# A change to a kernel

A Trainium2 kernel in Tile. Each change is traced through the code before it is run; then its result is given, and at the end why.

## The inputs

From the reference program:

~~~python
D_MODEL = 1024
BATCH = 1
SEQ = 1024
DEPTH = 1
DEC_BATCH = 8
DEC_SEQ = 16
PAST_LEN = 1024
CHUNK = 64
Q_BLOCK = 128
HG_HEADS = 4
HG_DK = 128
HG_DV = 128
MLA_HEADS = 4
MLA_NOPE = 128
MLA_ROPE = 64
MLA_V = 128
Q_LORA = 384
KV_LORA = 256
ROPE_THETA = 10000.0
MLA_SCALE = (MLA_NOPE + MLA_ROPE) ** -0.5
MIX_WIDTH = HG_HEADS * HG_DV + MLA_HEADS * MLA_V
IN_WIDTH = 2 * HG_HEADS * HG_DK + 2 * HG_HEADS * HG_DV + Q_LORA + KV_LORA + MLA_ROPE
D_FF = 2816
CONV_W = 3
EPS = 1e-6
kernel_name = 'hymba_hgrn2_mla_convglu_adaln_stream_step'
_drawn_inputs = setup_inputs
def setup_inputs(seed: int = 0) -> dict:
    key = jax.random.key(seed)
    ks = jax.random.split(key, 26)
    D = D_MODEL
    L = DEPTH
    def nrm(k, shape, scale):
        return jax.random.normal(k, shape, jnp.float32) * scale
    return {
        'x_prompt': nrm(ks[0], (BATCH, SEQ, D), 1.0),
        'x_sample': nrm(ks[1], (DEC_BATCH, DEC_SEQ, D), 1.0),
        'c_prompt': nrm(ks[2], (BATCH, D), 1.0),
        'c_sample': nrm(ks[3], (DEC_BATCH, D), 1.0),
        'cache_kv_latent': nrm(ks[4], (L, DEC_BATCH, PAST_LEN, KV_LORA), 1.0),
        'cache_k_rope': nrm(ks[5], (L, DEC_BATCH, PAST_LEN, MLA_ROPE), 1.0),
        'state_hgrn': nrm(ks[6], (L, DEC_BATCH, HG_HEADS, HG_DK, HG_DV), 0.5),
        'state_ffn_conv': nrm(ks[7], (L, DEC_BATCH, CONV_W - 1, D_FF), 1.0),
        'w_ada': nrm(ks[8], (L, D, 6 * D), 0.5 * D ** -0.5),
        'b_ada': nrm(ks[9], (L, 6 * D), 0.01),
        'norm_mix_gain': 1.0 + nrm(ks[10], (L, D), 0.02),
        'w_in': nrm(ks[11], (L, D, IN_WIDTH), D ** -0.5),
        'hg_lb_logits': nrm(ks[12], (L + 1, HG_HEADS * HG_DK), 0.1),
        'hg_norm_gain': 1.0 + nrm(ks[13], (L, HG_DV), 0.02),
        'mla_q_norm_gain': 1.0 + nrm(ks[14], (L, Q_LORA), 0.02),
        'mla_kv_norm_gain': 1.0 + nrm(ks[15], (L, KV_LORA), 0.02),
        'w_uq': nrm(ks[16], (L, Q_LORA, MLA_HEADS * (MLA_NOPE + MLA_ROPE)), Q_LORA ** -0.5),
        'w_uk': nrm(ks[17], (L, KV_LORA, MLA_HEADS, MLA_NOPE), KV_LORA ** -0.5),
        'w_uv': nrm(ks[18], (L, KV_LORA, MLA_HEADS, MLA_V), KV_LORA ** -0.5),
        'w_out': nrm(ks[19], (L, MIX_WIDTH, D), MIX_WIDTH ** -0.5),
        'norm_ffn_gain': 1.0 + nrm(ks[20], (L, D), 0.02),
        'w_up': nrm(ks[21], (L, D, 2 * D_FF), D ** -0.5),
        'conv_w': nrm(ks[22], (L, CONV_W, D_FF), CONV_W ** -0.5),
        'conv_b': nrm(ks[23], (L, D_FF), 0.01),
        'w_down': nrm(ks[24], (L, D_FF, D), D_FF ** -0.5),
        'final_norm_gain': 1.0 + nrm(ks[25], (D,), 0.02),
    }
def setup_inputs(seed=0):
    import zlib
    import numpy as np
    out = dict(_drawn_inputs(seed))
    spreads = {}
    factors = {'cache_kv_latent': 5.074,
     'cache_k_rope': 8.0,
     'norm_mix_gain': 2.996,
     'hg_norm_gain': 8.0,
     'mla_q_norm_gain': 8.0,
     'mla_kv_norm_gain': 3.011,
     'w_uq': 2.827,
     'w_uk': 3.138,
     'norm_ffn_gain': 8.876,
     'conv_b': 37.322,
     'final_norm_gain': 7.757}
    for name, (base, spread) in spreads.items():
        noise = np.random.default_rng([zlib.crc32(name.encode()), seed]).standard_normal(out[name].shape)
        drawn = base * np.exp(spread * noise) if base else spread * noise
        out[name] = __import__('jax').numpy.asarray(drawn.astype(out[name].dtype))
    for name, factor in factors.items():
        out[name] = (out[name] * factor).astype(out[name].dtype)
    return out
~~~

## The kernel

This version passes the check below. Parts that the changes do not touch are left out, as marked.

~~~python
import math
from contextlib import ExitStack
from itertools import chain
import numpy as np
import concourse.bacc as bacc
import concourse.bass as bass
import concourse.tile as tile
from concourse import mybir
from concourse.bass_utils import run_bass_kernel_spmd
F32 = mybir.dt.float32
F32R = mybir.dt.float32r
U8 = mybir.dt.uint8
AF = mybir.ActivationFunctionType
ALU = mybir.AluOpType
AX = mybir.AxisListType
P = 128
DM = 1024
SEQ = 1024
NB = 8
DS = 16
NSMP = NB * DS
T = SEQ + NSMP
PAST = 1024
HH = 4
QL = 384
KVL = 256
ROPE = 64
DFF = 2816
NFF = DFF // P
EPS = 1e-6
SCALE = (128 + 64) ** -0.5
HSCALE = 128 ** -0.5
KT = DM // P
TG = 384
NTG = 3
NT = T // P
HALF = T // 4
EXT = 2 + SEQ + NB * (DS + 2)
CV = EXT - 2
NEG = -3.0e38
SH1, SC1, G1, SH2, SC2, G2 = range(6)
ADA_BLOCKS = (
    [((SC1, i), (SH1, i)) for i in range(8)]
    + [((G1, 2 * i), (G1, 2 * i + 1)) for i in range(4)]
    + [((SC2, i), (SH2, i)) for i in range(8)]
    + [((G2, 2 * i), (G2, 2 * i + 1)) for i in range(4)]
)
V_BADA = 0
V_GMIX = 48
V_GFFN = 56
V_GFIN = 64
V_QG = 72
V_KVG = 75
V_HGG = 77
V_LB = 78
V_CW = 86
V_CB = 152
NV = 174
FB11, FB22, FB21, FT1, FT2, FT3, FT4 = range(7)
LEVELS = (0, 1, 2, 4, 8, 16)
def _masks():
    m = np.zeros((P, len(LEVELS), 32), np.float32)
    s = np.arange(P) % 32
    t = np.arange(32)
    for i, h in enumerate(LEVELS):
        if h == 0:
            ok = s[:, None] == t[None, :]
        else:
            ok = (
                (s[:, None] // (2 * h) == t[None, :] // (2 * h))
                & ((s[:, None] // h) % 2 == 0)
                & ((t[None, :] // h) % 2 == 1)
            )
        m[:, i] = ok
    return m
def _rope_tables():
    half = ROPE // 2
    inv = (10000.0 ** (-np.arange(half) / half)).astype(np.float32)
    pos = np.concatenate([np.arange(SEQ), np.tile(PAST + np.arange(DS), NB)]).astype(np.float32)
    ang = (pos[None, :] * inv[:, None]).astype(np.float32)
    cos = np.cos(ang.astype(np.float64)).astype(np.float32)
    sin = np.sin(ang.astype(np.float64)).astype(np.float32)
    return np.tile(cos, (4, 1)), np.concatenate([-sin, sin, -sin, sin], 0)
def layout(i):
    f = np.float32
    g = {k: np.asarray(v) for k, v in i.items()}
    c = np.ascontiguousarray
    x = np.concatenate([g["x_prompt"].reshape(SEQ, DM), g["x_sample"].reshape(NSMP, DM)], 0)
    r = {"x": c(x.T.reshape(KT, P, T))}
    cc = np.zeros((32, DM), f)
# ... lines 91 to 98 left out
    def unit(a):
        return a.reshape(a.shape[0] // P, P, a.shape[1]).transpose(1, 0, 2)
    def cols(a, o, n=P):
        return unit(a[:, o:o + n])
# ... lines 103 to 128 left out
    def ch(a):
        return a.reshape(-1, P).T
# ... lines 131 to 146 left out
OUTS = {
# ... lines 148 to 172 left out
class Layer:
    def __init__(self, tc, I, O, ctx):
        self.tc, self.nc, self.I, self.O = tc, tc.nc, I, O
        e = ctx.enter_context
        self.cp = e(tc.tile_pool(name="cp", bufs=1))
        self.pp = e(tc.tile_pool(name="pp", bufs=1, space=bass.MemoryType.PSUM))
        self.dp = e(tc.tile_pool(name="dp", bufs=1, space=bass.MemoryType.DRAM))
        self.wp = e(tc.tile_pool(name="wp", bufs=1))
        self.up = e(tc.tile_pool(name="up", bufs=1))
        self.n = 0
        self.slabs = {}
        self.bg, self.slow = [], []
    def name(self, s):
        self.n += 1
        return f"{s}{self.n}"
    def u(self, shape=(P, T), dt=F32, s="u"):
        return self.up.tile(list(shape), dt, tag="u", bufs=24, name=self.name(s))
    def b(self, shape=(P, T), dt=F32, s="b"):
        return self.up.tile(list(shape), dt, tag="b", bufs=12, name=self.name(s))
    def s(self, shape, dt=F32):
        return self.up.tile(list(shape), dt, tag="s", bufs=6, name=self.name("s"))
    def t(self, n=1, k="t"):
        return self.up.tile([P, n], F32, tag="t", bufs=12, name=self.name(k))
    def ps(self, tag="mm"):
        return self.pp.tile([P, 512], F32, tag=tag, bufs=4, name=self.name(tag))
    def w(self, shape, dt=F32):
        return self.wp.tile(list(shape), dt, tag="w", bufs=7, name=self.name("w"))
    def slab(self, kind, i, dt):
        if (kind, i, dt) not in self.slabs:
            self.slabs.pop((kind, i, F32 if dt == F32R else F32R), None)
            n = self.name(kind)
            if kind == "W":
                t = self.wp.tile([P, DM], dt, tag="w", bufs=7, name=n)
            else:
                t = self.up.tile([P, T if kind == "U" else EXT], dt, tag=kind.lower(), bufs=24 if kind == "U" else 12, name=n)
            self.slabs[kind, i, dt] = t
        return self.slabs[kind, i, dt]
    def U(self, i, n=T):
        return self.slab("U", i, F32R)[:, :n]
    def B(self, i, n=T, dt=F32):
        return self.slab("B", i, dt)[:, :n]
    def W(self, i, dt=F32R, n=DM):
        return self.slab("W", i, dt)[:, :n]
    def const(self, shape, dt=F32):
        return self.cp.tile(list(shape), dt, name=self.name("c"))
    def step(self, n):
        for _ in range(n):
            self.advance(self.bg)
        for _ in range(2):
            self.advance(self.slow)
    def advance(self, gens):
        for g in list(gens):
            if next(g, self) is self:
                gens.remove(g)
    def drain(self, gens=None):
        while gens or (gens is None and self.bg):
            self.advance(gens or self.bg)
    def wload(self, src, shape, eng=None, new=None):
        nc = self.nc
        w = new or self.w
        raw, hi, lo = w(shape), w(shape, F32R), w(shape, F32R)
# ... lines 234 to 242 left out
        return hi, lo
    def split(self, hi, lo, raw):
        self.nc.scalar.copy(hi, raw)
        self.nc.vector.tensor_sub(lo, raw, hi.bitcast(F32))
    def mm3(self, out, w, x, start, stop):
        mm = self.nc.tensor.matmul
        mm(out, lhsT=w[0], rhs=x[0], start=start, stop=False)
        mm(out, lhsT=w[0], rhs=x[1], start=False, stop=False)
        mm(out, lhsT=w[1], rhs=x[0], start=False, stop=stop)
    def rstd(self, r, v, l):
        nc = self.nc
        nc.scalar.activation(l, v, AF.Ln)
        nc.scalar.activation(r, l, AF.Exp, scale=-0.5)
        nc.vector.tensor_mul(l, r, r)
        nc.vector.scalar_tensor_tensor(l, v, -0.5, l, op0=ALU.mult, op1=ALU.mult)
        nc.vector.scalar_tensor_tensor(r, l, 1.5, r, op0=ALU.add, op1=ALU.mult)
    def ms(self, v, sq, n, tag="bg"):
        nc = self.nc
        w = sq.shape[-1]
        for o in range(0, w, 512):
            m = min(512, w - o)
            p = self.ps(tag)
            nc.tensor.matmul(p[:, :m], lhsT=self.ones, rhs=sq[:, o:o + m], start=True, stop=True)
            nc.vector.tensor_scalar(v[:, o:o + m], p[:, :m], 1.0 / n, EPS, op0=ALU.mult, op1=ALU.add)
    def explog(self):
        self.tc.keep_in_program_order(self.nc.scalar.preload_act_table_set("natural_log_exp_and_others"))
    def constants(self):
        nc, I = self.nc, self.I
        self.vec = self.const([P, NV])
        cst = self.const([P, 2 * P + 24])
        self.ident, self.ones = cst[:, :P], cst[:, P:2 * P]
        self.sel, self.of4, self.of2 = cst[:, 2 * P:2 * P + 18], cst[:, 2 * P + 18:2 * P + 22], cst[:, 2 * P + 22:]
        self.msk = self.const([P, len(LEVELS), 32], U8)
        self.mod = self.const([P, 6, KT, 9])
# ... lines 277 to 284 left out
        self.xs = [self.b(s="x") for _ in range(KT)]
# ... lines 286 to 290 left out
    def prepare(self):
        nc, I = self.nc, self.I
# ... lines 293 to 300 left out
        V = self.vec
# ... lines 302 to 316 left out
    def masks(self):
        mf = self.s([P, len(LEVELS), 32])
        self.nc.sync.dma_start(mf, self.I["msk"])
        self.nc.vector.tensor_copy(self.msk, mf)
    def ada_load(self, b, new=None):
        w = [(new or self.u)([P, 4, 256], s="wa") for _ in range(2)]
        for i in range(2):
            self.nc.sync.dma_start(w[i], self.I["w_ada"][b, :, 4 * i:4 * i + 4])
        return w
    def ada_mm(self, part, sc, w, first, last):
        for half in range(2):
            for j in range(4):
                self.nc.tensor.matmul(
                    part[32 * j:32 * j + 32, :256], lhsT=sc[:, 4 * half + j], rhs=w[half][:, j],
                    start=first and half == 0, stop=last and half == 1, tile_position=(0, 32 * j),
                )
    def ada_out(self, part, bs):
        nc = self.nc
        n = len(bs)
# ... lines 336 to 338 left out
        res = self.ps("bg")
# ... lines 340 to 352 left out
    def ada(self, b, w):
        part = self.ps("bg")
        self.ada_mm(part, self.sc[0], w, True, True)
        yield from self.ada_out(part, (b,))
    def ada_rest(self):
        for b in range(8, 24, 2):
            part = None
            for i in range(2):
                w = self.ada_load(b + i, self.b)
                yield
                part = part or self.ps("bg")
                self.ada_mm(part, self.sc[i], w, i == 0, i == 1)
            yield from self.ada_out(part, (b, b + 1))
    def smod(self, m, i):
        return self.mod[:, m, i, 1:9].unsqueeze(2).to_broadcast([P, NB, DS])
    def modulate(self, t, kt, sc, sh, lo, hi):
        nc = self.nc
        n = min(hi, SEQ) - lo
        if n > 0:
            nc.scalar.activation(t[:, :n], t[:, :n], AF.Identity, bias=self.mod[:, sh, kt, 0:1], scale=self.mod[:, sc, kt, 0:1])
        if hi > SEQ:
            v = t[:, n:].rearrange("p (b t) -> p b t", t=DS)
            nc.vector.tensor_mul(v, v, self.smod(sc, kt))
            nc.vector.tensor_add(v, v, self.smod(sh, kt))
    def front(self):
        nc, I = self.nc, self.I
        cs = [slice(TG * g, TG * g + TG) for g in range(NTG)]
        xs = self.xs
        h = self.h = [(self.u(dt=F32R, s="hh"), self.u(dt=F32R, s="hl")) for _ in range(KT)]
        r = {}
        def load(g):
            for kt in range(KT):
                nc.sync.dma_start(xs[kt][:, cs[g]], I["x"][kt, :, cs[g]])
        def weight(src, shape, new):
            raw, hi, lo = [f(shape, t) for f, t in zip(new, (F32, F32R, F32R))]
            nc.sync.dma_start(raw, src)
            def convert(eng, between=None):
                nc.scalar.copy(hi, raw)
                if between:
                    between()
                eng.tensor_sub(lo, raw, hi.bitcast(F32))
            return (hi, lo), convert
        def stats(g):
            c = cs[g]
            p = self.ps("bg")
# ... lines 398 to 416 left out
        def prep(kt, g):
            lo, hi = TG * g, min(TG * g + TG, SEQ)
            x, sc, sh = xs[kt], self.mod[:, SC1, kt, 0:1], self.mod[:, SH1, kt, 0:1]
            c = slice(lo, hi)
            nc.vector.scalar_tensor_tensor(x[:, c], x[:, c], sc, r[g][:, :hi - lo], op0=ALU.mult, op1=ALU.mult)
            nc.scalar.activation(h[kt][0][:, c], x[:, c], AF.Identity, bias=sh)
            nc.vector.scalar_tensor_tensor(h[kt][1][:, c], x[:, c], sh, h[kt][0][:, c].bitcast(F32), op0=ALU.add, op1=ALU.subtract)
            if hi < TG * g + TG:
                c = slice(SEQ, T)
                nc.vector.tensor_mul(x[:, c], x[:, c], r[g][:, hi - lo:])
                self.modulate(x[:, c], kt, SC1, SH1, SEQ, T)
                self.split(h[kt][0][:, c], h[kt][1][:, c], x[:, c])
        w, u = self.w, self.u
        W, wa = [], []
        banks = []
        def mult_u(i, kt, g, bank=None):
            w, b = W[i][0], bank or banks[i]
            self.mm3(b[:, :TG], (w[0][:, kt], w[1][:, kt]), (h[kt][0][:, cs[g]], h[kt][1][:, cs[g]]), kt == 0, kt == KT - 1)
        def mult_v(kt, j, bank):
            c = slice(P * j, P * j + P)
            w = W[3 + kt // 4][0]
            self.mm3(bank[:, :256], (h[kt][0][:, c], h[kt][1][:, c]), (w[0][:, kt % 4], w[1][:, kt % 4]), kt == 0, kt == KT - 1)
        def unit_w(j):
            W.append(weight(I["w_in"][j], [P, KT, P], (w, w, w)))
        def half_w(i, new):
            W.append(weight(I["w_hi"][0, :, 4 * i:4 * i + 4], [P, 4, 256], new))
# ... lines 443 to 458 left out
            banks += [self.ps("mm") for _ in range(4)] + [self.ps("bg") for _ in range(2)]
# ... lines 460 to 471 left out
                def us():
                    for i in range(2 if kt < 1 else 3):
                        for k in range(0 if i == 2 and kt == 1 else kt, kt + 1):
                            mult_u(i, k, 0)
                def vs_(n):
                    for k in range(0 if n == 2 else n, n + 1):
                        for j in range(3):
                            mult_v(k, j, banks[3 + j])
# ... lines 480 to 496 left out
        def out_u(i, g, bank):
            if i == 2:
                nc.scalar.mul(outs[i][:, cs[g]], bank[:, :TG], HSCALE)
            else:
                nc.scalar.copy(outs[i][:, cs[g]], bank[:, :TG])
        def out_v(j, bank):
            for i in range(2):
                nc.scalar.copy(vs[i][:, j], bank[:, P * i:P * i + P])
# ... lines 505 to 509 left out
            b = [self.ps("mm") for _ in range(3)]
# ... lines 511 to 523 left out
                p = self.ps("mm")
# ... lines 525 to 528 left out
    def fill(self):
        while self.queue and len(self.ahead) < 2:
            self.ahead.append(self.wload(*self.queue.pop(0)))
    def next_weight(self):
        self.fill()
        w = self.ahead.pop(0)
        self.fill()
        return w
    def unit(self, j, scale=None, steps=4, new=None):
        nc = self.nc
        w = self.next_weight()
# ... lines 540 to 551 left out
        return o
    def vpair(self, pr, steps=3):
        nc = self.nc
        ws = [self.next_weight() for _ in range(2)]
# ... lines 556 to 568 left out
    def hgrn(self, hd, hf, hg, hq, v):
        nc, I = self.nc, self.I
# ... lines 571 to 585 left out
        A = self.s([P, NT, 32])
        AF_ = self.b([P, NT, P], s="AF")
        nc.gpsimd.memset(AF_, 0.0)
        for li, h in enumerate(LEVELS + (32,)):
# ... lines 590 to 592 left out
            else:
                X = self.b(s="X")
                def vw(a, i):
                    return a[:, :ns].rearrange("p (n two h) -> p n two h", two=2, h=h)[:, :, i]
# ... lines 597 to 612 left out
            pb = self.ps("bg")
# ... lines 614 to 635 left out
        X = self.b([P, 8, 2, 64], s="X")
        def half(a, i):
            return a[:, :SEQ].rearrange("p (j c t) -> p j c t", c=2, t=64)[:, :, i]
# ... lines 639 to 649 left out
        pb = self.ps("bg")
# ... lines 651 to 661 left out
            pb = self.ps("bg")
# ... lines 663 to 666 left out
        S = self.b([P, 8, P], s="S")
        for o in range(0, 8, 4):
            pb = self.ps("bg")
# ... lines 670 to 683 left out
        pu = [self.ps("bg") for _ in range(2)]
# ... lines 685 to 691 left out
        pb = self.ps("bg")
# ... lines 693 to 699 left out
        ot, sq = self.b(s="ot"), self.b(s="sq")
# ... lines 701 to 703 left out
            pb = self.ps("bg")
# ... lines 705 to 720 left out
            p = self.ps("bg")[:, :TG]
# ... lines 722 to 729 left out
    def phase_b(self):
        self.mix = [self.dp.tile([P, T], F32, name=self.name("mix")) for _ in range(8)]
# ... lines 732 to 749 left out
        acc, sq = self.b(s="acc"), self.b(s="sq")
# ... lines 751 to 778 left out
    def latent_q(self, cq):
        yield from self.normed(cq, V_QG, QL)
        for t in cq:
            hi, lo = self.u(dt=F32R, s="cqh"), self.u(dt=F32R, s="cql")
            self.split(hi, lo, t)
            self.cqs.append((hi, lo))
            yield
    def latent_kv(self, lat):
        nc = self.nc
        yield from self.normed(lat, V_KVG, KVL)
        for j, t in enumerate(lat):
            nc.scalar.dma_start(self.O["lat_o"][j], t)
            hi, lo = self.b([P, SEQ], F32R, s="lh"), self.b([P, SEQ], F32R, s="ll")
            self.split(hi, lo, t[:, :SEQ])
            nc.gpsimd.tensor_copy(self.lat_s[:, j], t[:, SEQ:])
            self.lats.append((hi, lo))
            yield
    def rope_k(self, kp):
        nc = self.nc
        yield from self.rope(kp, self.b)
        nc.scalar.dma_start(self.O["kpe_o"], kp[:ROPE])
        self.kph, self.kpl = self.b([P, SEQ], F32R, s="kh"), self.b([P, SEQ], F32R, s="kl")
        self.split(self.kph, self.kpl, kp[:, :SEQ])
        nc.scalar.copy(self.kp_s, kp[:, SEQ:])
        yield
# ... lines 804 to 821 left out
        nc, I, V = self.nc, self.I, self.vec
# ... lines 823 to 832 left out
        lat.append(self.unit(15, steps=2, new=self.b))
        lat.append(self.unit(16, steps=2, new=self.b))
# ... lines 835 to 842 left out
        order = (4, 0, 1, 2, 3, 5)
# ... lines 844 to 886 left out
    def keys(self, pr):
        nc = self.nc
        K = []
# ... lines 890 to 901 left out
        V = []
# ... lines 903 to 917 left out
        for p, _ in pieces:
# ... lines 919 to 936 left out
        nc, mm = self.nc, self.nc.tensor.matmul
# ... lines 938 to 966 left out
            pb = self.ps("bg")
# ... lines 968 to 981 left out
        po = self.ps("bg")
# ... lines 983 to 994 left out
    def sample_mla(self):
        nc, I, mm = self.nc, self.I, self.nc.tensor.matmul
# ... lines 997 to 1000 left out
            p = self.ps("bg")
# ... lines 1002 to 1006 left out
        p = self.ps("bg")
# ... lines 1008 to 1010 left out
        for pr in range(NB // 2):
# ... lines 1012 to 1041 left out
            pb = self.ps("bg")
# ... lines 1043 to 1046 left out
                ps.append(self.ps("bg"))
# ... lines 1048 to 1068 left out
            PT = self.u([P, NT, P], s="PT")
            for o in range(0, NT, 4):
                m = min(4, NT - o)
                pb = self.ps("bg")
# ... lines 1073 to 1077 left out
            po = self.ps("bg")
# ... lines 1079 to 1085 left out
            pb = self.ps("bg")
# ... lines 1087 to 1094 left out
        pb = self.ps("bg")
# ... lines 1096 to 1103 left out
    def phase_c(self):
# ... lines 1105 to 1107 left out
        for pr in range(2):
            K, V = self.keys(pr)
# ... lines 1110 to 1123 left out
        self.values(soft[0], soft[1], self.weights_t(soft[1], soft[2]), soft[3])
    def sumsq(self, acc, x, first, eng=None):
        nc = self.nc
        eng = eng or nc.gpsimd
        if first:
            nc.scalar.activation(acc, x, AF.Square)
        else:
            sq = self.s([P, TG])
            nc.scalar.activation(sq, x, AF.Square)
            eng.tensor_add(acc, acc, sq)
    def out_weights(self):
        nc = self.nc
        while self.queue and not self.ahead:
            i = self.n_out % 2
            self.n_out += 1
            raw, hi, lo = [a.rearrange("p (k n) -> p k n", n=P) for a in (self.W(5 + i, F32), self.W(2 * i), self.W(2 * i + 1))]
            nc.sync.dma_start(raw, self.I["w_out"][self.queue.pop(0)])
            with self.tc.high_priority():
                nc.scalar.copy(hi, raw)
                nc.vector.tensor_sub(lo[:, :7], raw[:, :7], hi[:, :7].bitcast(F32))
                nc.gpsimd.tensor_sub(lo[:, 7:], raw[:, 7:], hi[:, 7:].bitcast(F32))
            self.ahead.append((hi, lo))
    def mixed(self, hf, ms):
        nc = self.nc
        n = 2 * HALF
        for k in range(0, KT, 2):
            raw, hi, lo = self.u([P, 2, n], s="mr"), self.u([P, 2, n], F32R, s="mh"), self.u([P, 2, n], F32R, s="ml")
            for i in range(2):
                nc.sync.dma_start(raw[:, i], self.mix[k + i][:, n * hf:n * hf + n])
            self.split(hi, lo, raw)
            ms += [(hi[:, i], lo[:, i]) for i in range(2)]
            yield
    def x2_slab(self, hf, k):
        if hf == 1 and k > 1:
            if k not in self.x2_more:
                self.x2_more[k] = self.u([P, 2, 2 * HALF], s="x2")
            return self.x2_more[k]
        return self.B((4, 6)[hf] + k).rearrange("p (two n) -> p two n", two=2)
    def proj_out(self, hf, ms, steps):
        nc = self.nc
        n = 2 * HALF
        base = n * hf
        st = self.B((10, 8)[hf]).rearrange("p (two n) -> p two n", two=2)
        acc, sq = st[:, 0], st[:, 1]
        self.x2_more, kept = {}, self.kept
        order = ((0, 1, 2, 3, 4, 5, 6, 7), (6, 7, 0, 1, 2, 3, 4, 5))[hf]
        for i, d in enumerate(order):
            x2 = self.x2_slab(hf, d % 4)[:, d // 4]
            nc.sync.dma_start(x2, self.I["x"][d, :, base:base + n])
            if hf and i < 2:
                w = kept[i]
            else:
                w = self.ahead.pop(0)
            if i < KT - 1 if hf == 0 else i:
                self.out_weights()
            self.kept = self.kept[-1:] + [w]
            for c in (slice(0, HALF), slice(HALF, n)):
                p = self.ps()
                for k in range(KT):
                    self.mm3(p[:, :HALF], (w[0][:, k], w[1][:, k]), [a[:, c] for a in ms[k]], k == 0, k == KT - 1)
                self.residual(x2[:, c], p, d, base + c.start, G1)
                self.step(steps)
            nc.scalar.dma_start(self.x2d[d][:, base:base + n], x2)
            nc.scalar.activation(sq if i else acc, x2, AF.Square)
            if i:
                nc.vector.tensor_add(acc, acc, sq)
        return acc
    def form_slabs(self, hf):
        if hf == 0:
            s = [self.U(i) for i in range(14)]
        else:
            s = [self.U(i) for i in range(14, 20)] + [self.B(i, T, F32R) for i in range(4, 8)] + [self.U(i) for i in range(20, 24)]
        s = [a.rearrange("p (k n) -> p k n", n=HALF) for a in s]
        order = (FB11, FB21, FB22, FT1, FT2, FT4, FT3)
        return {f: (s[2 * i], s[2 * i + 1]) for i, f in enumerate(order)}
    def norm2(self, hf, acc, forms):
        nc = self.nc
        n = 2 * HALF
        base = n * hf
        rv = self.B((11, 3)[hf]).rearrange("p (two n) -> p two n", two=2)
        r, v = rv[:, 0], rv[:, 1]
        for i in range(2):
            c = slice(HALF * i, HALF * i + HALF)
            p = self.ps("bg")[:, :HALF]
            nc.tensor.matmul(p, lhsT=self.ones, rhs=acc[:, c], start=True, stop=True)
            nc.vector.tensor_scalar(v[:, c], p, 1.0 / DM, EPS, op0=ALU.mult, op1=ALU.add)
        yield
        self.rstd(r, v, acc if hf == 0 else self.B(2, n))
        yield
        xs = [self.x2_slab(hf, k) for k in range(4)]
        forms.update(self.form_slabs(hf))
        if hf == 0:
            bs = [self.B(i).rearrange("p (k n) -> p k n", n=HALF) for i in range(4)]
        else:
            bs = [self.B(2).rearrange("p (k n) -> p k n", n=HALF)] + [self.u([P, 4, HALF], s="nb") for _ in range(3)]
        b12, b11, b22, b21 = bs
        for k in (2, 3, 0, 1):
            x = xs[k]
            nc.vector.tensor_mul(x, x, r.unsqueeze(1).to_broadcast([P, 2, n]))
            for i, outs in enumerate(((b12, b11), (b22, b21))):
                d = k + 4 * i
                for c, o in enumerate(outs):
                    lo = base + HALF * c
                    m = max(0, min(HALF, SEQ - lo))
                    nc.scalar.activation(o[:, k, :m], x[:, i, HALF * c:HALF * c + m], AF.Identity, bias=self.mod[:, SH2, d, 0:1], scale=self.mod[:, SC2, d, 0:1])
                    if m < HALF:
                        y, z = [a.rearrange("p (b t) -> p b t", t=DS) for a in (x[:, i, HALF * c + m:HALF * c + HALF], o[:, k, m:])]
                        nc.gpsimd.tensor_mul(z, y, self.smod(SC2, d))
                        nc.gpsimd.tensor_add(z, z, self.smod(SH2, d))
            yield
        def split(f, x):
            self.split(*forms[f], x)
        split(FB11, b11)
        yield
        split(FB21, b21)
        yield
        nc.vector.tensor_sub(b11, b12, b11)
        split(FB22, b22)
        yield
        nc.vector.tensor_sub(b12, b22, b12)
        nc.vector.tensor_sub(b22, b22, b11)
        split(FT1, b11)
        yield
        split(FT2, b22)
        nc.vector.tensor_sub(b21, b21, b22)
        yield
        split(FT4, b21)
        yield
        split(FT3, b12)
        yield
    def residual(self, x2, p, d, lo, m):
        nc = self.nc
        n = x2.shape[-1]
        k = min(n, SEQ - lo)
        nc.vector.scalar_tensor_tensor(x2[:, :k], p[:, :k], self.mod[:, m, d, 0:1], x2[:, :k], op0=ALU.mult, op1=ALU.add)
        if k < n:
            t = self.tmp()
            nc.vector.tensor_mul(t.rearrange("p (b t) -> p b t", t=DS), p[:, k:n].rearrange("p (b t) -> p b t", t=DS), self.smod(m, d))
            (nc.gpsimd if m == G1 else nc.vector).tensor_add(x2[:, k:], x2[:, k:], t)
    def phase_d(self):
        self.x2d = [self.dp.tile([P, T], F32, name=self.name("x2d")) for _ in range(KT)]
        self.forms = {}, {}
        ms0, ms1 = [], []
        self.drain([self.mixed(0, ms0)])
        self.bg = [chain(*self.bg, self.mixed(1, ms1))]
        acc0 = self.proj_out(0, ms0, 2)
        self.drain()
        self.drain(self.slow) if self.slow else None
        self.bg.append(self.norm2(0, acc0, self.forms[0]))
        for _ in range(6):
            self.advance(self.bg)
        acc1 = self.proj_out(1, ms1, 1)
        self.drain()
        self.prep = self.prepare_up(0)
        self.pieces = [next(self.prep) for _ in range(7)]
        self.drain([self.norm2(1, acc1, self.forms[1])])
    def prepare_up(self, j):
        nc, I = self.nc, self.I
        a, v = [self.B(i, DM).rearrange("p (k n) -> p k n", n=P) for i in (10, 11)]
        nc.sync.dma_start(a, I["w_up"][j, 0])
        nc.sync.dma_start(v, I["w_up"][j, 1])
        yield
        def form(i, x):
            t = self.W(i).rearrange("p (two k n) -> p two k n", two=2, n=P)
            self.split(t[:, 0], t[:, 1], x)
            return t[:, 0], t[:, 1]
        hi, lo = [self.W(i).rearrange("p (k n) -> p k n", n=P) for i in (0, 1)]
        self.split(hi, lo, a)
        yield [(hi[:, :4], lo[:, :4]), (hi[:, 4:], lo[:, 4:])]
        s1 = self.slab("B", 9, F32)[:, T // 2:T // 2 + 512].rearrange("p (k n) -> p k n", n=P)
        nc.vector.tensor_add(s1, v[:, :4], v[:, 4:])
        nc.vector.tensor_sub(v[:, :4], a[:, :4], v[:, :4])
        nc.vector.tensor_sub(a[:, :4], s1, a[:, :4])
        yield form(2, a[:, :4])
        yield form(3, s1)
        yield form(4, v[:, :4])
        yield form(5, v[:, 4:])
        nc.vector.tensor_sub(a[:, 4:], a[:, 4:], a[:, :4])
        yield form(6, a[:, 4:])
    def tmp(self):
        return self.s([P, P])
    def ffn(self):
        nc = self.nc
        self.gd = [self.dp.tile([P, T], F32, name=self.name("gd")) for _ in range(NFF)]
        sin, sout = self.s([P, NFF, NB, 2]), self.s([P, NFF, 9, 2])
        nc.sync.dma_start(sin, self.I["st_c"])
        for j in range(NFF):
            self.up_pair(j, sin, sout)
        nc.scalar.dma_start(self.O["cv_o"], sout)
        self.down()
    def up_pair(self, j, sin, sout):
        nc, V = self.nc, self.vec
        e = self.slab("B", (1, 3)[j % 2], F32)
        c, v = self.slab("B", 2, F32), self.B(0 if j < NFF - 1 else 1)
        nc.gpsimd.memset(e[:, :2], 0.0)
        nc.gpsimd.tensor_copy(self.seqs(e, 2)[:, :, :2], sin[:, j])
        (_, (a11, a12), s2, s1, s3, a22, s4) = self.pieces
        nxt = self.prepare_up(j + 1) if j + 1 < NFF else iter(())
        self.pieces = [next(nxt, None)]
        X, Y, W = {}, {}, {}
        p1, u3 = [self.slab("B", i, F32)[:, :T // 2].rearrange("p (h n) -> p h n", h=2) for i in (8, 9)]
        u2 = self.slab("B", 8, F32)[:, T // 2:T].rearrange("p (h n) -> p h n", h=2)
        def mult(acc, w, f, h, start, stop):
            hi, lo = self.forms[h][f]
            out = acc[h][:, :HALF]
            for k in range(4):
                for i, (l, x) in enumerate(((w[0], hi), (w[0], lo), (w[1], hi))):
                    nc.tensor.matmul(out, lhsT=l[:, k], rhs=x[:, k], start=start and k == 0 and i == 0, stop=stop and k == 3 and i == 2, skip_group_check=True)
        def snap(t, h):
            nc.scalar.copy(t[:, h], X[h][:, :HALF])
        def put_a(s, acc, h, i):
            lo = 2 * HALF * h + HALF * i
            hi = min(lo + HALF, SEQ)
            nc.vector.tensor_add(e[:, 2 + lo:2 + hi], s[:, h, :hi - lo], acc[h][:, :hi - lo])
            if hi - lo < HALF:
                x, y = [q.rearrange("p (b t) -> p b t", t=DS) for q in (s[:, h, hi - lo:], acc[h][:, hi - lo:HALF])]
                nc.vector.tensor_add(self.seqs(e, 2)[:, :, 2:], x, y)
        def do_p1(h):
            X[h] = self.ps("mm")
            mult(X, a11, FB11, h, True, True)
            snap(p1, h)
        def do_p2(h):
            Y[h] = self.ps("bg")
            mult(Y, a12, FB21, h, True, True)
            put_a(p1, Y, h, 1)
        def do_p6(h):
            mult(X, s2, FT2, h, False, True)
            snap(u2, h)
        def do_p5(h):
            W[h] = self.ps("bg")
            mult(W, s1, FT1, h, True, True)
        def do_p7(h):
            mult(X, s3, FT3, h, False, True)
            snap(u3, h)
            o = 2 * HALF * h
            nc.vector.tensor_add(v[:, o:o + HALF], u3[:, h], W[h][:, :HALF])
        def do_p4(h):
            mult(X, a22, FT4, h, False, True)
            o = 2 * HALF * h + HALF
            nc.scalar.copy(v[:, o:o + HALF], X[h][:, :HALF])
        def do_p3(h):
            mult(W, s4, FB22, h, False, True)
            put_a(u2, W, h, 0)
        steps = (do_p1, do_p2, do_p6, do_p5, do_p7, do_p4, do_p3)
        def more():
            self.pieces.append(next(nxt, None))
        if j in (0, NFF - 1):
            for h in range(2):
                for f in steps:
                    f(h)
            for _ in range(5):
                more()
        else:
            for i, f in enumerate(steps):
                for h in range(2):
                    f(h)
                if i >= 2:
                    more()
        nc.gpsimd.tensor_copy(sout[:, j, :NB], e[:, SEQ:SEQ + 18 * 8].rearrange("p (n c) -> p n c", c=18)[:, :, :2])
        nc.gpsimd.tensor_copy(sout[:, j, NB], e[:, EXT - 2:])
        w = [V[:, V_CW + NFF * i + j:V_CW + NFF * i + j + 1] for i in range(3)]
        nc.scalar.activation(c[:, :CV], e[:, :CV], AF.Identity, bias=V[:, V_CB + j:V_CB + j + 1], scale=w[0])
        for i in (1, 2):
            nc.vector.scalar_tensor_tensor(c[:, :CV], e[:, i:i + CV], w[i], c[:, :CV], op0=ALU.mult, op1=ALU.add)
        nc.scalar.activation(c[:, :CV], c[:, :CV], AF.Gelu)
        nc.vector.tensor_mul(v[:, :SEQ], v[:, :SEQ], c[:, :SEQ])
        vs = v[:, SEQ:].rearrange("p (b t) -> p b t", t=DS)
        nc.vector.tensor_mul(vs, vs, self.seqs(c, 2)[:, :, :DS])
        nc.scalar.dma_start(self.gd[j], v)
        more()
    def down(self):
        nc, I, V = self.nc, self.I, self.vec
        LAST = 2
        count = 0
        def two(a):
            return a[:, :896].rearrange("p (two n) -> p two n", two=2)
        wraw = [self.B(10, DM), self.B(11, DM)] + [self.W(i, F32) for i in range(4)]
        graw = [self.B(0, 896)] + [self.W(i, F32, 896) for i in (4, 5)]
        def load(jp, c):
# ... lines 1403 to 1423 left out
            pd = [self.ps("bg" if d < 4 else "mm") for d in range(KT - 1)]
            def mult(d, j, w, g):
                self.mm3(pd[d][:, :n], [a[:, P * d:P * d + P] for a in w], g, j == 0, j == NFF - 1)
# ... lines 1427 to 1434 left out
            pd.append(self.ps("mm"))
# ... lines 1436 to 1461 left out
        self.drain()
    def seqs(self, a, o):
        return a[:, SEQ + o:SEQ + o + NB * (DS + 2)].rearrange("p (b t) -> p b t", t=DS + 2)
    def pool_d(self, c):
        return (1, 2, 4) if c.start == 0 else () if c.stop == T else (1, 2, 3, 5, 6, 7)
    def final(self, c, x2, parts, v, r):
        nc = self.nc
        last = c.start == 0
# ... lines 1470 to 1487 left out
def body(tc, I, O):
    with ExitStack() as ctx:
        L = Layer(tc, I, O, ctx)
        L.constants()
        L.phase_b()
        L.phase_c()
        L.phase_d()
        L.ffn()
def kernel(**inputs):
    arrays = layout(inputs)
    nc = bacc.Bacc("TRN2", target_bir_lowering=False, num_devices=1)
    I = {k: nc.dram_tensor(f"in_{k}", a.shape, mybir.dt.from_np(a.dtype), kind="ExternalInput").ap() for k, a in arrays.items()}
    O = {k: nc.dram_tensor(f"out_{k}", list(s), F32, kind="ExternalOutput").ap() for k, s in OUTS.items()}
    with tile.TileContext(nc) as tc:
        body(tc, I, O)
    r = run_bass_kernel_spmd(nc, [{f"in_{k}": a for k, a in arrays.items()}], core_ids=[0])
    return unlayout({k: r.results[0][f"out_{k}"] for k in OUTS})
~~~

## The check

Each version is built for the chip and then run in the instruction-level simulator with its race detector on. The run must end, and the outputs must be finite and agree with the reference within bounds. A version can fail by a data race, a semaphore race, a deadlock, NaN or inf, wrong values, a read of memory that it has not written, or a refusal by the build. The simulator fills memory that was never written with NaN and refuses most reads of bytes that still belong to an earlier tile. Tile gives a tile its slot at its first write; tiles of one tag take their slots in the order in which the code first writes them, while other ready work may be reordered; a deadlock over slots is found when the kernel is built.

## Change 1, to the kernel above

~~~diff
--- before.py
+++ after.py
@@ -1,5 +1,5 @@
 import math
-from contextlib import ExitStack
+from contextlib import ExitStack, nullcontext
 from itertools import chain
 import numpy as np
 import concourse.bacc as bacc
@@ -56,7 +56,7 @@
 V_CW = 86
 V_CB = 152
 NV = 174
-FB11, FB22, FB21, FT1, FT2, FT3, FT4 = range(7)
+FB11, FB22, FB21, FT1, FT2, FT3, FT4, FB12 = range(8)
 LEVELS = (0, 1, 2, 4, 8, 16)
 def _masks():
     m = np.zeros((P, len(LEVELS), 32), np.float32)
@@ -1166,6 +1166,7 @@
         st = self.B((10, 8)[hf]).rearrange("p (two n) -> p two n", two=2)
         acc, sq = st[:, 0], st[:, 1]
         self.x2_more, kept = {}, self.kept
+        v = self.B(3, 2 * n)[:, n:] if hf else None
         order = ((0, 1, 2, 3, 4, 5, 6, 7), (6, 7, 0, 1, 2, 3, 4, 5))[hf]
         for i, d in enumerate(order):
             x2 = self.x2_slab(hf, d % 4)[:, d // 4]
@@ -1177,17 +1178,30 @@
             if i < KT - 1 if hf == 0 else i:
                 self.out_weights()
             self.kept = self.kept[-1:] + [w]
+            end = hf == 1 and i == KT - 1
             for c in (slice(0, HALF), slice(HALF, n)):
                 p = self.ps()
                 for k in range(KT):
                     self.mm3(p[:, :HALF], (w[0][:, k], w[1][:, k]), [a[:, c] for a in ms[k]], k == 0, k == KT - 1)
-                self.residual(x2[:, c], p, d, base + c.start, G1)
+                    if end and c.start and k == KT - 2:
+                        self.mean(acc, v, slice(0, HALF))
+                with self.tc.high_priority() if end else nullcontext():
+                    self.residual(x2[:, c], p, d, base + c.start, G1)
+                    if end:
+                        nc.scalar.activation(sq[:, c], x2[:, c], AF.Square)
+                        nc.vector.tensor_add(acc[:, c], acc[:, c], sq[:, c])
                 self.step(steps)
             nc.scalar.dma_start(self.x2d[d][:, base:base + n], x2)
-            nc.scalar.activation(sq if i else acc, x2, AF.Square)
-            if i:
-                nc.vector.tensor_add(acc, acc, sq)
-        return acc
+            if not end:
+                nc.scalar.activation(sq if i else acc, x2, AF.Square)
+                if i:
+                    nc.vector.tensor_add(acc, acc, sq)
+        return acc, sq
+    def mean(self, acc, v, c):
+        nc = self.nc
+        p = self.ps("bg")[:, :HALF]
+        nc.tensor.matmul(p, lhsT=self.ones, rhs=acc[:, c], start=True, stop=True)
+        nc.vector.tensor_scalar(v[:, c], p, 1.0 / DM, EPS, op0=ALU.mult, op1=ALU.add)
     def form_slabs(self, hf):
         if hf == 0:
             s = [self.U(i) for i in range(14)]
@@ -1196,61 +1210,80 @@
         s = [a.rearrange("p (k n) -> p k n", n=HALF) for a in s]
         order = (FB11, FB21, FB22, FT1, FT2, FT4, FT3)
         return {f: (s[2 * i], s[2 * i + 1]) for i, f in enumerate(order)}
-    def norm2(self, hf, acc, forms):
+    def norm2(self, acc, forms):
         nc = self.nc
         n = 2 * HALF
-        base = n * hf
-        rv = self.B((11, 3)[hf]).rearrange("p (two n) -> p two n", two=2)
+        rv = self.B(11).rearrange("p (two n) -> p two n", two=2)
         r, v = rv[:, 0], rv[:, 1]
         for i in range(2):
-            c = slice(HALF * i, HALF * i + HALF)
-            p = self.ps("bg")[:, :HALF]
-            nc.tensor.matmul(p, lhsT=self.ones, rhs=acc[:, c], start=True, stop=True)
-            nc.vector.tensor_scalar(v[:, c], p, 1.0 / DM, EPS, op0=ALU.mult, op1=ALU.add)
-        yield
-        self.rstd(r, v, acc if hf == 0 else self.B(2, n))
-        yield
-        xs = [self.x2_slab(hf, k) for k in range(4)]
-        forms.update(self.form_slabs(hf))
-        if hf == 0:
-            bs = [self.B(i).rearrange("p (k n) -> p k n", n=HALF) for i in range(4)]
-        else:
-            bs = [self.B(2).rearrange("p (k n) -> p k n", n=HALF)] + [self.u([P, 4, HALF], s="nb") for _ in range(3)]
+            self.mean(acc, v, slice(HALF * i, HALF * i + HALF))
+        yield
+        self.rstd(r, v, acc)
+        yield
+        forms.update(self.form_slabs(0))
+        bs = [self.B(i).rearrange("p (k n) -> p k n", n=HALF) for i in range(4)]
         b12, b11, b22, b21 = bs
         for k in (2, 3, 0, 1):
-            x = xs[k]
+            x = self.x2_slab(0, k)
             nc.vector.tensor_mul(x, x, r.unsqueeze(1).to_broadcast([P, 2, n]))
             for i, outs in enumerate(((b12, b11), (b22, b21))):
-                d = k + 4 * i
                 for c, o in enumerate(outs):
-                    lo = base + HALF * c
-                    m = max(0, min(HALF, SEQ - lo))
-                    nc.scalar.activation(o[:, k, :m], x[:, i, HALF * c:HALF * c + m], AF.Identity, bias=self.mod[:, SH2, d, 0:1], scale=self.mod[:, SC2, d, 0:1])
-                    if m < HALF:
-                        y, z = [a.rearrange("p (b t) -> p b t", t=DS) for a in (x[:, i, HALF * c + m:HALF * c + HALF], o[:, k, m:])]
-                        nc.gpsimd.tensor_mul(z, y, self.smod(SC2, d))
-                        nc.gpsimd.tensor_add(z, z, self.smod(SH2, d))
+                    self.shifted(o[:, k], x[:, i, HALF * c:HALF * c + HALF], k + 4 * i)
             yield
-        def split(f, x):
-            self.split(*forms[f], x)
-        split(FB11, b11)
-        yield
-        split(FB21, b21)
-        yield
+        for f, b in ((FB11, b11), (FB21, b21), (FB22, b22)):
+            self.split(*forms[f], b)
+            yield
+        yield from self.sums(bs, forms)
+    def shifted(self, o, x, d):
+        self.nc.scalar.activation(o, x, AF.Identity, bias=self.mod[:, SH2, d, 0:1], scale=self.mod[:, SC2, d, 0:1])
+    def sums(self, bs, forms):
+        nc = self.nc
+        b12, b11, b22, b21 = bs
         nc.vector.tensor_sub(b11, b12, b11)
-        split(FB22, b22)
-        yield
         nc.vector.tensor_sub(b12, b22, b12)
         nc.vector.tensor_sub(b22, b22, b11)
-        split(FT1, b11)
-        yield
-        split(FT2, b22)
+        self.split(*forms[FT2], b22)
         nc.vector.tensor_sub(b21, b21, b22)
         yield
-        split(FT4, b21)
-        yield
-        split(FT3, b12)
-        yield
+        self.split(*forms[FT1], b11)
+        yield
+        self.split(*forms[FT4], b21)
+        yield
+        self.split(*forms[FT3], b12)
+        yield
+    def norm2_late(self, acc, sq, forms):
+        nc = self.nc
+        n = 2 * HALF
+        m = HALF - P
+        rv = self.B(3).rearrange("p (two n) -> p two n", two=2)
+        r, v = rv[:, 0], rv[:, 1]
+        xs = [self.x2_slab(1, k) for k in range(4)]
+        b12 = self.B(2).rearrange("p (k n) -> p k n", n=HALF)
+        b11, b22, b21 = [self.u([P, 4, HALF], s="nb") for _ in range(3)]
+        forms.update(self.form_slabs(1))
+        forms[FB12] = forms[FT1]
+        for c in range(2):
+            cs = slice(HALF * c, HALF * c + HALF)
+            if c:
+                self.mean(acc, v, cs)
+            self.rstd(r[:, cs], v[:, cs], sq[:, cs])
+            for k in (2, 3, 0, 1):
+                x = xs[k][:, :, cs]
+                nc.vector.tensor_mul(x, x, r[:, cs].unsqueeze(1).to_broadcast([P, 2, HALF]))
+                for i, o in enumerate((b12, b22) if c else (b11, b21)):
+                    if c:
+                        nc.gpsimd.tensor_copy(o[:, k, m:], x[:, i, m:])
+                        self.shifted(o[:, k, :m], x[:, i, :m], k + 4 * i)
+                    else:
+                        self.shifted(o[:, k], x[:, i], k + 4 * i)
+            for i, (f, o) in enumerate(((FB12, b12), (FB22, b22)) if c else ((FB11, b11), (FB21, b21))):
+                if c:
+                    z = o[:, :, m:].rearrange("p k (b t) -> p k b t", t=DS)
+                    for op, w in ((nc.vector.tensor_mul, SC2), (nc.vector.tensor_add, SH2)):
+                        op(z, z, self.mod[:, w, 4 * i:4 * i + 4, 1:].unsqueeze(3).to_broadcast([P, 4, NB, DS]))
+                self.split(*forms[f], o)
+            yield
+        yield from self.sums((b12, b11, b22, b21), forms)
     def residual(self, x2, p, d, lo, m):
         nc = self.nc
         n = x2.shape[-1]
@@ -1266,17 +1299,18 @@
         ms0, ms1 = [], []
         self.drain([self.mixed(0, ms0)])
         self.bg = [chain(*self.bg, self.mixed(1, ms1))]
-        acc0 = self.proj_out(0, ms0, 2)
+        acc0, _ = self.proj_out(0, ms0, 2)
         self.drain()
         self.drain(self.slow) if self.slow else None
-        self.bg.append(self.norm2(0, acc0, self.forms[0]))
+        self.bg.append(self.norm2(acc0, self.forms[0]))
         for _ in range(6):
             self.advance(self.bg)
-        acc1 = self.proj_out(1, ms1, 1)
+        acc1, sq1 = self.proj_out(1, ms1, 1)
         self.drain()
         self.prep = self.prepare_up(0)
         self.pieces = [next(self.prep) for _ in range(7)]
-        self.drain([self.norm2(1, acc1, self.forms[1])])
+        self.late = self.norm2_late(acc1, sq1, self.forms[1])
+        next(self.late)
     def prepare_up(self, j):
         nc, I = self.nc, self.I
         a, v = [self.B(i, DM).rearrange("p (k n) -> p k n", n=P) for i in (10, 11)]
@@ -1290,6 +1324,11 @@
         hi, lo = [self.W(i).rearrange("p (k n) -> p k n", n=P) for i in (0, 1)]
         self.split(hi, lo, a)
         yield [(hi[:, :4], lo[:, :4]), (hi[:, 4:], lo[:, 4:])]
+        if j == 0:
+            t = [self.s([P, 3, P], F32R) for _ in range(3)]
+            self.split(t[0], t[1], v[:, :3])
+            self.split(t[2][:, 0], t[2][:, 1], v[:, 3])
+            self.v0 = [[t[i][:, k] for k in range(3)] + [t[2][:, i]] for i in range(2)]
         s1 = self.slab("B", 9, F32)[:, T // 2:T // 2 + 512].rearrange("p (k n) -> p k n", n=P)
         nc.vector.tensor_add(s1, v[:, :4], v[:, 4:])
         nc.vector.tensor_sub(v[:, :4], a[:, :4], v[:, :4])
@@ -1331,8 +1370,10 @@
                     nc.tensor.matmul(out, lhsT=l[:, k], rhs=x[:, k], start=start and k == 0 and i == 0, stop=stop and k == 3 and i == 2, skip_group_check=True)
         def snap(t, h):
             nc.scalar.copy(t[:, h], X[h][:, :HALF])
+        def at(h, i):
+            return 2 * HALF * h + HALF * (i if h == 0 else 1 - i)
         def put_a(s, acc, h, i):
-            lo = 2 * HALF * h + HALF * i
+            lo = at(h, i)
             hi = min(lo + HALF, SEQ)
             nc.vector.tensor_add(e[:, 2 + lo:2 + hi], s[:, h, :hi - lo], acc[h][:, :hi - lo])
             if hi - lo < HALF:
@@ -1355,11 +1396,11 @@
         def do_p7(h):
             mult(X, s3, FT3, h, False, True)
             snap(u3, h)
-            o = 2 * HALF * h
+            o = at(h, 0)
             nc.vector.tensor_add(v[:, o:o + HALF], u3[:, h], W[h][:, :HALF])
         def do_p4(h):
             mult(X, a22, FT4, h, False, True)
-            o = 2 * HALF * h + HALF
+            o = at(h, 1)
             nc.scalar.copy(v[:, o:o + HALF], X[h][:, :HALF])
         def do_p3(h):
             mult(W, s4, FB22, h, False, True)
@@ -1367,12 +1408,40 @@
         steps = (do_p1, do_p2, do_p6, do_p5, do_p7, do_p4, do_p3)
         def more():
             self.pieces.append(next(nxt, None))
-        if j in (0, NFF - 1):
+        def plain(i, f1, f2, tag, order):
+            g, u = self.ps(tag), self.ps(tag)
+            ws = [[[[a[:, k] for k in range(4)] for a in m] for m in (a11, a12)], [self.v0, [[a[:, k] for k in range(4)] for a in a22]]]
+            seq = [(k, q, b) for k in order for q in range(2) for b in range(2)] if i else [(k, q, b) for q in range(2) for k in order for b in range(2)]
+            for k, q, b in seq:
+                hi, lo = self.forms[1][(f1, f2)[b]]
+                w = ws[q][b]
+                self.mm3((g, u)[q][:, :HALF], (w[0][k], w[1][k]), (hi[:, k], lo[:, k]), k == order[0] and b == 0, k == order[-1] and b == 1)
+            lo = at(1, i)
+            hi = min(lo + HALF, SEQ)
+            nc.scalar.copy(e[:, 2 + lo:2 + hi], g[:, :hi - lo])
+            if hi - lo < HALF:
+                nc.scalar.copy(self.seqs(e, 2)[:, :, 2:], g[:, hi - lo:HALF].rearrange("p (b t) -> p b t", t=DS))
+            nc.scalar.copy(v[:, lo:lo + HALF], u[:, :HALF])
+        if j == 0:
+            for i, f in enumerate(steps):
+                f(0)
+                if i == 1:
+                    next(self.late)
+            plain(1, FB11, FB21, "mm", (2, 3, 0, 1))
+            plain(0, FB12, FB22, "bg", (2, 3, 0, 1))
+            more()
+            next(self.late)
+            next(self.late)
+            more()
+            more()
+            for _ in self.late:
+                pass
+            for _ in range(2):
+                more()
+        elif j == NFF - 1:
             for h in range(2):
                 for f in steps:
                     f(h)
-            for _ in range(5):
-                more()
         else:
             for i, f in enumerate(steps):
                 for h in range(2):
~~~

### Trace

1. The diff, in order:
- `FB12` added as index 7; `nullcontext` imported.
- `proj_out`: for hf=1, `v` is a view of B(3) columns 576:1152. The last output block squares and accumulates per half, and `mean` (a `bg` bank) sits inside the last matmul group. It now returns `acc, sq`.
- `norm2` handles half 0 only. `shifted`, `sums` and `norm2_late` are new; half 1's column halves swap roles.
- `phase_d`: one step of `late` runs there, the rest later.
- `prepare_up(0)`: three `s` tiles form `v0`.
- `up_pair`: `at` remaps columns; `plain` does half 1 of j=0 directly; `late` and `more` interleave.

2. B(3) during `proj_out(1)`. Could `v` overwrite b21 of `norm2(0)`? The new `norm2` yields 1+1+4+3+4 = 13 times. Six advances precede, covering mean, rstd and k=2,3,0,1. `self.step(1)` runs 16 times in `proj_out(1)`, and 15 of them come before `mean(acc, v, slice(0, HALF))` in the last pass. The generator has therefore ended in trace order, and both uses share the one slab ("B",3,F32), so Tile orders them.

3. The early mean. It reads acc[:, 0:288] at i=7, c=288:576, k=6. The c=0 pass already issued `tensor_add(acc[:, c], acc[:, c], sq[:, c])`. Its PSUM tile is a separate `bg` bank from the open `mm` group. The Trainium skill's PSUM page says a starting matmul clears bits only in its own bank and quadrants, so the open sum survives. `if not end` skips the whole-width add, so nothing is counted twice.

4. B(8) holds acc at 0:576 and sq at 576:1152, while `up_pair(0)` puts p1 at 0:576 and u2 at 576:1152. Does p1 destroy acc before the second mean? Before `next(self.late)` at i==1, only `do_p1(0)` and `do_p2(0)` run. `snap(p1, 0)` writes columns 0:288, and the second mean reads 288:576. u2[:, 0] is 576:864, written at i=2, whereas late's scratch for c=1 is 864:1152. No h=1 snap occurs for j=0. The bytes needed are intact.

5. `v` in `norm2_late`: rv[:, 1] of B(3) is columns 576:1152, the same bytes as the view in `proj_out`. Columns 0:288 of v come from the early mean, and 288:576 from `if c: self.mean(...)`. Both precede their `rstd`.

6. Swapped halves. For half 1, c=0 (tokens 576..863) fills b11,b21 and c=1 (864..1151) fills b12,b22. Half 0 keeps c=0 in b12,b22. `at(1,1)` = 576 and `at(1,0)` = 864; `at(0,1)` = 288 and `at(0,0)` = 0. The p1+Y product belongs to b11/b21 and goes to i=1; u2+W goes to i=0; v follows the same split. Columns match for j≥1 as well.

7. Sample columns. m = 288-128 = 160 and 1024-864 = 160. The raw scaled x is copied to o[:, k, 160:], then one multiply and one add with `self.mod[:, w, 4 * i:4 * i + 4, 1:]`, shape [P,4,8], broadcast to [P,4,8,16]. Unit k + 4i matches row k of slice 4i. Is the operand legal on VectorE? It has three free dims; the Trainium skill gives the tensor-tensor layout three 3-D patterns, and partitions are carried separately. All starts are at partition 0. It fits.

8. Sums order. Old: T1=b12-b11, T3=b22-b12, T2=b22-T1, T4=b21-T2. `sums` computes the same; FB22 is split before b22 changes, and FB11/FB21 before b11 and b21 do.

9. FB12 shares B4/B5 with FT1. First write is the FB12 split at the second `next`; `plain(0, FB12, FB22)` reads; FT1 is split at the fourth `next`, after plain. It is one tile, so the write-after-read is tracked. The F32 tiles of B4/B5 were last read in `norm2(0)`, so they can release. The B6/B7 F32R tiles (FT2) are first written in `sums`, after the last read of x at c=1.

10. Slots of tag `u` (24). Half 0's forms take 14. x2_more takes 2, b11 and b21 take 2, and U14..U17 take 4: 22. b22 makes 23. After both x2_more tiles are last read in c=1's loop they free: 21, then U18,U19 make 23. FT4's U20,U21 would make 25, but b22 (last read by `tensor_sub(b21, b21, b22)`) and b11 (the FT1 split) are finished first: 21+2 = 23. FT3: at most 25 with b21 still held, but b21's last read is the FT4 split, giving 24. Does any release wait on a later write? FT1 waits for plain's matmuls, which need U14..U19 and B4/B5, all written earlier. The chain has no cycle.

11. Tag `s`: six slots. Three v0 tiles, sin and sout make five. v0 is 384 floats wide, below sout's 396, so the slot does not grow. Tag `w` is untouched.

12. `v0` values. `split` reads v[:, :3] and v[:, 3] before `tensor_sub(v[:, :4], ...)`. The list is three views plus t[2][:, i], so hi and lo each give four [P,P] blocks. For the value half, W = [v0, a22], and a22 is `form(5, v[:, 4:])`, unmodified. For the gate half, a11 and a12 are the two halves of a. Correct.

13. `plain` trips. i=1 order: k=2,q=0,b=0 starts g; k=2,q=1,b=0 starts u; k=1,b=1 stops each. i=0 runs q=0 fully, then q=1, with the same flags. g and u are separate banks. Outputs: e[578:866] from i=1, then e[866:1026] plus the samples from g[160:288]; v at 576:864 and 864:1152. Together with h=0's 0:576 every column is written.

14. PSUM tags. `mm`: X[0] and plain's two, 3 of 4. `bg`: Y[0], mean, W[0], then g and u; the fifth needs Y[0], which `put_a` has already released.

15. `more` counts for j=0: one initial `next`, then 1+2+2, then the closing `more()`: 7, as the unpacking needs. `prepare_up(1)` first overwrites W slabs after both plains. Late finishes before `c` (B(2), formerly b12) is written. e is B(1) and v is B(0), both idle since `norm2(0)`. `late` yields six times: one in phase_d, one at i==1, two explicit, two in the loop.

16. Left-out code (`constants`, `down`) reads neither new name on the printed lines. Activation tables: Ln/Exp now run inside `up_pair(0)` ahead of Gelu; loads are placed by the compiler.

17. No fault is found. The riskiest access is p1 and u2 landing on acc and sq in B(8); it is closed by `f(0)` touching only the h=0 half before `next(self.late)`. The next risk is `u` slot pressure, closed by the FT2, FT1, FT4 order in `sums`. The change should run to the end with matching values.

Verdict before the run: it passes the check (chance of passing: 86 in 100).

### Result

The version passed the check. It also gave the right result on a Trainium2 chip.

## Why change 1 passed

A near version deadlocked:

~~~text
DeadlockException: Deadlock detected!
Tile W1340_13035 (needed by I-13062, InstDMACopy from kernel.py::1477) is waiting for a slot of tag 'w' of pool 'wp' (bufs=7); all of that tag's slots are held by W1022_6802, W1023_6803, W1163_8126, W1164_8129, W1165_8133, W987_6697, W988_6698.
Tile B1346_13041 (needed by I-13575, InstDMACopy from kernel.py::1513) is waiting for a slot of tag 'b' of pool 'up' (bufs=12); all of that tag's slots are held by B1019_6798, B1112_7540, B1129_7566, B1130_7567, B1131_7568, B1132_7569, B1133_7590, B1162_8118, B1175_8145, B1176_8146, B1177_8147, B1178_8148.
[cut]
~~~

From that version to this one:

~~~diff
--- before.py
+++ after.py
@@ -1244,11 +1244,11 @@
         nc.vector.tensor_sub(b22, b22, b11)
         self.split(*forms[FT2], b22)
+        nc.vector.tensor_sub(b21, b21, b22)
         yield
         self.split(*forms[FT1], b11)
         yield
+        self.split(*forms[FT4], b21)
+        yield
         self.split(*forms[FT3], b12)
-        nc.vector.tensor_sub(b21, b21, b22)
-        yield
-        self.split(*forms[FT4], b21)
         yield
     def norm2_late(self, acc, sq, forms):
@@ -1326,7 +1326,8 @@
         yield [(hi[:, :4], lo[:, :4]), (hi[:, 4:], lo[:, 4:])]
         if j == 0:
-            t = self.U(20, DM).rearrange("p (two k n) -> p two k n", two=2, n=P)
-            self.split(t[:, 0], t[:, 1], v[:, :4])
-            self.v0 = t[:, 0], t[:, 1]
+            t = [self.s([P, 3, P], F32R) for _ in range(3)]
+            self.split(t[0], t[1], v[:, :3])
+            self.split(t[2][:, 0], t[2][:, 1], v[:, 3])
+            self.v0 = [[t[i][:, k] for k in range(3)] + [t[2][:, i]] for i in range(2)]
         s1 = self.slab("B", 9, F32)[:, T // 2:T // 2 + 512].rearrange("p (k n) -> p k n", n=P)
         nc.vector.tensor_add(s1, v[:, :4], v[:, 4:])
@@ -1410,10 +1411,10 @@
         def plain(i, f1, f2, tag, order):
             g, u = self.ps(tag), self.ps(tag)
-            ws = ((a11, a12), (self.v0, a22))
+            ws = [[[[a[:, k] for k in range(4)] for a in m] for m in (a11, a12)], [self.v0, [[a[:, k] for k in range(4)] for a in a22]]]
             seq = [(k, q, b) for k in order for q in range(2) for b in range(2)] if i else [(k, q, b) for q in range(2) for k in order for b in range(2)]
             for k, q, b in seq:
                 hi, lo = self.forms[1][(f1, f2)[b]]
                 w = ws[q][b]
-                self.mm3((g, u)[q][:, :HALF], (w[0][:, k], w[1][:, k]), (hi[:, k], lo[:, k]), k == order[0] and b == 0, k == order[-1] and b == 1)
+                self.mm3((g, u)[q][:, :HALF], (w[0][k], w[1][k]), (hi[:, k], lo[:, k]), k == order[0] and b == 0, k == order[-1] and b == 1)
             lo = at(1, i)
             hi = min(lo + HALF, SEQ)
~~~

Tag `u` has 24 slots and is the tight place. After FB22 is split, half 0's forms hold 14, U14 to U19 hold 6, and b11, b21 and b22 hold 3: 23. `nc.vector.tensor_sub(b21, b21, b22)` frees b22 and the FT1 split frees b11 (21). FT4 adds U20 and U21 (23), frees b21 (22), and FT3 brings it to exactly 24. The deciding line is `self.split(*forms[FT4], b21)` standing before the FT3 split.

The near version split FT3 first, with `self.v0` already in U20. Even if b22 is freed early, 14 + 6 + U20 + b21 + U22 + U23 is 24. U21, the low half of FT4, needs a 25th slot, and b21 cannot release until that same split has read it.

Recounted with only v0 moved to tag `s` and the old order kept, the FT4 pair still reaches 25 (not run). So the order decides, and the move of v0 adds room.

The rule is the slot rule stated with the check, applied to the code. The printed message lines name only `w` and `b` waits by DMA copies, with the rest cut. They are likely later loads stuck behind the stalled FT4 split; a `u` line is not shown.

The trace in hindsight. The forecast was right. Step 10 decided it: recounted, its 22, 23, 21, 23, 23 and 24 for tag `u` all hold, and it names the order that frees b21 before FT3. Step 17 gives that order as the closing line, though it puts the B(8) overlap first; the near run shows slot pressure was where the near version broke.

The pass settles the doubts over the early mean, the swapped column halves, the `bg` slots in step 14 and the seven pieces in step 15. Step 16 rested on left-out lines of `constants` and `down`.

To carry over. When a change reorders or delays splits into slabs of a full tag, recount the live slots at every first write, and check that a temporary whose last reader is a split is released before the next pair of slabs needs slots.
